# A change to a kernel

A Trainium2 kernel in raw Bass. Each change is traced through the code before it is run; then its result is given, and at the end why.

## The inputs

From the reference program:

~~~python
D_MODEL = 1024
BATCH = 1
SEQ = 256
DEPTH = 2
D_CONV = D_MODEL // 2
D_POOL = D_MODEL // 2
CONV_K = 31
POOL_WINDOWS = (2, 4, 8, 16)
N_POOL_GROUPS = len(POOL_WINDOWS)
POOL_GROUP = D_POOL // N_POOL_GROUPS
POOL_OUT_GROUP = D_MODEL // N_POOL_GROUPS
N_BRANCHES = 2
D_IN = 2 * D_CONV + D_POOL + N_BRANCHES * D_MODEL
N_EXPERT_GROUPS = 4
EXPERTS_PER_GROUP = 8
N_EXPERTS = N_EXPERT_GROUPS * EXPERTS_PER_GROUP
TOP_K = 2
D_EXPERT = D_MODEL // 4
N_MOD = 6
EPS = 1e-6
HEAD_DIM = 64
DIFF_HEADS = 4
DIFF_VDIM = 2 * HEAD_DIM
SB_HEADS = 8
DIFF_WIDTH = DIFF_HEADS * DIFF_VDIM
SB_WIDTH = SB_HEADS * HEAD_DIM
MIX_WIDTH = DIFF_WIDTH + SB_WIDTH
DIFF_QK = DIFF_HEADS * 2 * HEAD_DIM
SB_QK = SB_HEADS * HEAD_DIM
IN_WIDTH = 2 * DIFF_QK + DIFF_WIDTH + 2 * SB_QK + SB_WIDTH
Q_BLOCK = 128
PEER_HEADS = 8
N_KEYS = 128
N_EXPERTS_2 = N_KEYS * N_KEYS
PEER_TOPK = 16
HALF_Q = 128
QUERY_DIM = 2 * HALF_Q
TOKEN_CHUNK = 128
DEEPNORM_ALPHA = (2.0 * DEPTH) ** 0.25
LN_EPS = 1e-5
def setup_inputs(seed=0):
    out = dict(first_inputs(seed))
    for name, value in second_inputs(seed + 1).items():
        if name != "x":
            out[name + "_2"] = value
    return out
def setup_inputs(seed=0):
    import zlib
    import numpy as np
    out = dict(_drawn_inputs(seed))
    spreads = {}
    factors = {'conv_b': 3.312,
     'conv_ln_g': 2.701,
     'conv_ln_b': 4.582,
     'b_conv_out': 3.813,
     'b_router_group': 4.485,
     'b_router_expert': 4.693,
     'subln_g_2': 5.442}
    for name, (base, spread) in spreads.items():
        noise = np.random.default_rng([zlib.crc32(name.encode()), seed]).standard_normal(out[name].shape)
        drawn = base * np.exp(spread * noise) if base else spread * noise
        out[name] = __import__('jax').numpy.asarray(drawn.astype(out[name].dtype))
    for name, factor in factors.items():
        out[name] = (out[name] * factor).astype(out[name].dtype)
    return out
~~~

## The kernel

This version passes the check below. Parts that the changes do not touch are left out, as marked.

~~~python
import math
from contextlib import ExitStack
import concourse.bass as bass
import numpy as np
from concourse import mybir
F32 = mybir.dt.float32
BF16 = mybir.dt.bfloat16
F32R = mybir.dt.float32r
U32 = mybir.dt.uint32
I32 = mybir.dt.int32
ALU = mybir.AluOpType
ACT = mybir.ActivationFunctionType
AX = mybir.AxisListType
P = 128
D = 1024
T = 256
L = 2
KC = D // P
TH = T // P
CK = 31
DCONV = 512
CC = DCONV // P
# ... lines 23 to 25 left out
TOP = 2
EPS1, EPS2 = 1e-6, 1e-5
HD = 64
DH, SH = 4, 8
PH, PTOP, NK = 8, 16, 128
# ... lines 31 to 34 left out
SLOTS = 3
TILE = 2048
# ... lines 37 to 40 left out
J_CONV = J_POOL + POOL_T
J_OUT = J_CONV + CONV_T
# ... lines 43 to 49 stand in the diff
J_U = J_KEY + KEY_T
J_V = J_U + U_T
TILES2 = J_V + U_T
TILES = L * (TILES1 + TILES2)
LIN2_T = IN2_T + WO_T + WQ_T
# ... lines 55 to 61 stand in the diff
MOE_ORDER = []
for _p in range(MOE_PAIRS + 1):
# ... lines 64 to 66 left out
MOE_ROUNDS = len(MOE_ORDER) // MOE_SLOTS
AT_TOKEN, AT_WEIGHT, AT_EXPERT, AT_N = 0, 1, 2, 32
# ... lines 69 to 72 left out
ADA_SLOTS = 4
ADA_STEP = 2
assert ADA_GROUPS * 4 * ADA_N == 6 * D
# ... lines 76 to 81 stand in the diff
UN_WO, UN_WQ, UN_SC, UN_U = 12, 16, 24, 32
UNITS2 = UN_U + U_T
# ... lines 84 to 86 left out
def columns(parts):
    at, out = 0, {}
# ... lines 89 to 92 left out
COL1, NCOL1 = columns([("norm_g", KC), ("b_ada", 6 * KC), ("conv_w", CC * CK), ("conv_b", CC),
                       ("ln_g", CC), ("ln_b", CC), ("b_out", KC), ("pool_scale", KC), ("ffn_g", KC),
                       ("router_w", KC * NR), ("router_b", NR)])
COL2, NCOL2 = columns([("subln_g", 1), ("keep", 1), ("lambda_init", 1), ("ln1_g", KC), ("ln1_b", KC),
                       ("ln2_g", KC), ("ln2_b", KC), ("lam_q", 2 * HD), ("lam_k", 2 * HD)])
COLC, NCOLC = columns([("final_g", KC), ("c", KC)])
def program(nc, w_ada, wstream, w_moe, x_in, params1, params2, consts, inv_count, out):
    ctx = ExitStack()
    with ctx:
        def sb(name, shape, dt=F32):
            return ctx.enter_context(nc.sbuf_tensor(name, shape, dt))
        def sem(name):
            return ctx.enter_context(nc.semaphore(name))
        slot = [sb(f"slot{i}", [P, TILE]) for i in range(SLOTS)]
        w_hi = [sb(f"w_hi{i}", [P, HALF], F32R) for i in range(2)]
        w_lo = [sb(f"w_lo{i}", [P, HALF], F32R) for i in range(2)]
        arena = sb("arena", [P, NK, T])
        xT = sb("xT", [P, KC, T])
        iota = sb("iota", [P, 2 * T])
        ident = sb("ident", [P, P])
# ... lines 113 to 140 stand in the diff
        act_lo = [x_parts[:, 1, b, :] for b in range(2)]
        def par(t, cols, name):
# ... lines 143 to 146 left out
        def flat(at, n):
            return arena[:, at:at + n, :].rearrange("p a b -> p (a b)")
# ... lines 149 to 159 left out
        PPAD = [flat(77 + 5 * i, 5)[:, 0:CC * (T + 16)].rearrange("p (c t) -> p c t", c=CC) for i in range(4)]
        PLD = area(97, 4)
# ... lines 162 to 170 left out
        PICK = flat(16, 8).rearrange("p (q h s) -> p q h s", q=TOP, h=TH)
        XS = flat(24, 18).rearrange("p (k s) -> p k s", k=KC)
# ... lines 173 to 179 stand in the diff
        Y_HI, Y_LO = w_lo[0], w_lo[1]
        DQ, DK, SQT, SKT = area(0, 4), area(4, 4), area(8, 4), area(12, 4)
        DV = flat(16, 4).rearrange("p (h n) -> p h n", h=TH)
        SV = flat(20, 4).rearrange("p (h n) -> p h n", h=TH)
# ... lines 184 to 186 left out
        ATT = [area(40 + i, 1) for i in range(2)]
# ... lines 188 to 198 left out
        LN_STD, LN_SCALE, LN_SHIFT = (flat(8, 1)[:, 40 + 8 * i:42 + 8 * i] for i in range(3))
# ... lines 200 to 219 left out
        acc = ctx.enter_context(nc.psum_tensor("acc", [P, 4, 512], F32))
        duo = ctx.enter_context(nc.psum_tensor("duo", [P, 2, 512], F32))
        lin = [ctx.enter_context(nc.psum_tensor(f"lin{i}", [P, 512], F32))[:, :] for i in range(LB - 1)]
# ... lines 223 to 229 left out
        slot_free = [sem(f"slot_free{i}") for i in range(SLOTS)]
# ... lines 231 to 249 left out
        values_done = sem("values_done")
        lin_free = sem("lin_free")
        stat_in, stat_out = sem("stat_in"), sem("stat_out")
        var_ready, std_ready = sem("var_ready"), sem("std_ready")
        h_ready = sem("h_ready")
# ... lines 255 to 261 stand in the diff
        tok_turned, tok_hi, tok_lo = sem("tok_turned"), sem("tok_hi"), sem("tok_lo")
# ... lines 263 to 269 stand in the diff
        y_lo_ready, spread_done = sem("y_lo_ready"), sem("spread_done")
# ... lines 271 to 275 left out
        sc_done, smax_ready, e_ready = sem("sc_done"), sem("smax_ready"), sem("e_ready")
        att_ready, tr_done, tr_out = sem("att_ready"), sem("tr_done"), sem("tr_out")
# ... lines 278 to 281 left out
        spv_done, spv_hi, mixt_hi = sem("spv_done"), sem("spv_hi"), sem("mixt_hi")
# ... lines 283 to 290 stand in the diff
        final_ready, stored = sem("final_ready"), sem("stored")
# ... lines 292 to 300 left out
        def _(sp):
# ... lines 302 to 308 left out
            def block1_tile(l, j):
                s = j % SLOTS
                turn = l * (TILES1 // SLOTS) + j // SLOTS
                sp.wait_ge(slot_free[s], turn + 1)
                sp.dma_start(slot[s][:, :], wstream[turn * SLOTS + s]).then_inc(w_loaded[s], 16)
            def stream(first, n):
                with sp.Fori(0, n) as i:
                    for s in range(SLOTS):
                        sp.wait_ge(slot_free[s], first + i + 1)
                        sp.dma_start(slot[s][:, :], wstream[(first + i) * SLOTS + s]).then_inc(w_loaded[s], 16)
# ... lines 319 to 328 stand in the diff
                for n in range(first, first + ADA_SLOTS):
                    ada_tile(n)
                for j in range(SLOTS, TILES1):
                    block1_tile(l, j)
                    at = first + ADA_SLOTS + ADA_STEP * (j - SLOTS)
                    for n in range(at, min(at + ADA_STEP, last)):
                        ada_tile(n)
# ... lines 336 to 353 stand in the diff
            pool.dma_start(xT[:, :, :], x_in[:, :, :]).then_inc(x_loaded, 16)
            pool.dma_start(par1[:, 0:NCOL1], params1[0]).then_inc(par1_loaded, 16)
            pool.dma_start(invc[:, :, :], inv_count[:, :, :]).then_inc(inv_loaded, 16)
# ... lines 357 to 408 left out
        def _(pe):
# ... lines 410 to 419 left out
            def linear(count, j, rhs, unit, base_unit):
# ... lines 421 to 428 left out
                last.then_inc(slot_free[j % SLOTS], 1)
            for s in range(SLOTS):
                pe.sem_inc(slot_free[s], 1)
            for s in range(MOE_SLOTS):
                pe.sem_inc(moe_free[s], 1)
            pe.sem_inc(half_done, 2)
# ... lines 435 to 441 stand in the diff
            zero_row = zeros[:, 0:1].to_broadcast([P, 512])
# ... lines 443 to 445 left out
            def close_acc(done):
                for b in range(4):
                    last = mm(acc[:, b, :], zeros[:, :], zero_row, start=False, stop=True)
                last.then_inc(done, 1)
            def half_tile(rings, c, j0, pairs, outs, closed, x_low=None, x_first=False):
                pe.wait_ge(hi_ready, pairs * 2 + c + 1)
                hi, lo = w_hi[c % 2], w_lo[c % 2]
                def add(out_, w, x, start, stop):
                    a, b = (x, w) if x_first else (w, x)
                    return mm(out_, a, b, start=start, stop=stop)
                for out_, terms in outs:
                    for i, (cols_, x) in enumerate(terms):
                        add(out_, hi[:, cols_], x[0], start=(closed and i == 0), stop=False)
                if x_low is not None:
                    pe.wait_ge(*x_low)
                for out_, terms in outs:
                    for cols_, x in terms:
                        last = add(out_, hi[:, cols_], x[1], start=False, stop=False)
                last.then_inc(hi_used, 1)
                if c % 2 == 0:
                    pe.wait_ge(split_ready, pairs + c // 2 + 2)
                else:
                    j = j0 + c // 2
                    pe.wait_ge(slot_free[j % SLOTS], rings + j // SLOTS + 2)
                for out_, terms in outs:
                    for i, (cols_, x) in enumerate(terms):
                        last = add(out_, lo[:, cols_], x[0], start=False, stop=(closed and i == len(terms) - 1))
                last.then_inc(half_done, 1)
            def gather_bank(k):
                return acc[:, k % 7, :] if k % 7 < 4 else lin[k % 7 - 4]
            def whole_x(k):
                return slice(k * P, (k + 1) * P), (x_hi[:, k, :], x_lo[:, k, :])
# ... lines 478 to 650 left out
            with pe.Fori(0, L) as l:
                rings = l * (TILES2 // SLOTS) + L * (TILES1 // SLOTS)
                units = l * UNITS2 + BASE2
                stat0 = l * 4 + (L * 4 + 1)
                pairs = l * PAIRS2
                def split_linear(t):
# ... lines 657 to 684 stand in the diff
                    return slice((hh % 2) * HD, (hh % 2 + 1) * HD)
                def sb_scores(hh):
                    if hh >= 2:
                        pe.wait_ge(zs_ready, l * SH + hh - 1)
                    bank, r, c = sb_bank[hh % 2], sb_rows(hh), hh // 2
                    mm(bank[:, 0:T], SKT[r, c, 0:P], SQT[r, c, :], start=True, stop=True)
                    mm(bank[:, T:SW], SKT[r, c, P:T], SQT[r, c, P:T], start=True, stop=True).then_inc(z_done, 1)
                def sb_sums(hh):
# ... lines 693 to 698 left out
                    mm(bank[:, T:SW], later[:, :], LS[:, hh, T:SW], start=True, stop=True).then_inc(sums_done, 1)
                def sb_values(w4):
                    for q in range(2):
                        pe.wait_ge(ww_ready, l * (SH // 2) + (2 * w4 + q + 1))
                        for hh in (4 * w4 + 2 * q, 4 * w4 + 2 * q + 1):
                            o, c = sb_bank[w4][sb_rows(hh), :], hh // 2 % 2
                            mm(o[:, c * T:(c + 1) * T], SV[:, 0, hh * HD:(hh + 1) * HD], WW[:, hh, 0:T],
                               start=True, stop=False)
# ... lines 707 to 713 stand in the diff
                for d in range(8):
                    b, h = divmod(d, DH)
# ... lines 716 to 721 stand in the diff
                    for kb in range(b + 1):
                        last = nc.tensor.transpose(lin[d % 2][:, kb * P:(kb + 1) * P],
# ... lines 724 to 729 stand in the diff
                    last = mm(o[:, P:T], DV[:, 1, h * P:(h + 1) * P], ATT_T[:, h, 1, P:T], start=False, stop=True)
# ... lines 731 to 776 left out
                pe.wait_ge(lin_free, units + UN_SC + LB)
                w = loaded(rings, J_KEY)[:, :].rearrange("p (s n) -> p s n", s=HP)
                for s in range(8):
                    th, q = divmod(s, 4)
                    pe.wait_ge(lin_free, units + UN_SC + s + 1)
                    for a in range(4):
                        hp = 4 * q + a
                        last = mm(lin[(UN_SC + s) % LB][:, a * P:(a + 1) * P], QT[:, hp, th * P:(th + 1) * P],
# ... lines 785 to 798 stand in the diff
                        a = q * TH + th
# ... lines 800 to 821 stand in the diff
                    for a in range(2):
                        outs = token_outs(lambda th: (act_hi[a][:, th * P:(th + 1) * P],
# ... lines 824 to 833 left out
        def _(act):
            A = nc.scalar.activation
            def gather_bank(k):
# ... lines 837 to 843 stand in the diff
                act.wait_ge(hi_used, number + c + 1)
                if c % 2 == 0:
                    act.wait_ge(split_ready, pairs + c // 2 + 1)
                else:
                    act.wait_ge(slot_free[(j - 1) % SLOTS], rings + (j - 1) // SLOTS + 2)
# ... lines 849 to 854 stand in the diff
                act.wait_ge(half_done, number + 2)
            def unit1(l, u):
# ... lines 857 to 867 left out
                return lin[u % LB]
            def unit2(l, u):
# ... lines 870 to 877 stand in the diff
                    tile_through(count, J_KEY)
                return lin[u % LB]
            def root(value, src, dst):
                act.wait_ge(var_ready, value)
                A(dst, src, ACT.Sqrt).then_inc(std_ready, 1)
            act.sem_inc(lin_free, LB)
# ... lines 884 to 972 left out
            with act.Fori(0, L) as l:
                units = l * UNITS2 + BASE2
                rings = l * (TILES2 // SLOTS) + L * (TILES1 // SLOTS)
# ... lines 976 to 991 stand in the diff
                    root(L * 3 + 1 + l * 2 + n + 1, LN_STD, LN_STD)
                    act.wait_ge(ln_scaled, l * 2 + n + 1)
                    A(ZN[:, 1, :], acc[:, 2:4, :].rearrange("p b n -> p (b n)"), ACT.Identity,
                      scale=LN_SCALE[:, 1:2], bias=LN_SHIFT[:, 1:2]).then_inc(far_ready, 1)
                    g, b = par(par2, COL2, name_g), par(par2, COL2, name_b)
                    for k in range(KC):
                        act.wait_ge(ln_turned, l * 8 + n * 4 + k // 2 + 1)
                        last = A(xT[:, k, :], turned_bank(k // 2)[:, k % 2 * T:(k % 2 + 1) * T], ACT.Identity,
                                 scale=g[:, k:k + 1], bias=b[:, k:k + 1])
# ... lines 1001 to 1012 left out
                def move(d):
                    b, h = divmod(d, DH)
                    act.wait_ge(tr_done, l * 8 + d + 1)
                    A(ATT_T[:, h, 0:b + 1, b * P:(b + 1) * P],
                      lin[d % 2][:, 0:(b + 1) * P].rearrange("p (k q) -> p k q", k=b + 1),
                      ACT.Copy).then_inc(tr_out, 1)
                def sb_decay(hh):
                    act.wait_ge(zs_ready, l * SH + hh + 1)
                    A(LS[:, hh], ZS[:, hh], ACT.Abs)
# ... lines 1022 to 1026 left out
                def sb_weights(q):
                    pair = slice(2 * q, 2 * q + 2)
                    act.wait_ge(wl_ready, l * SH + (2 * q + 2))
                    A(WW[:, pair], WW[:, pair], ACT.Exp).then_inc(ww_ready, 1)
                for d in range(8):
                    soft(d)
# ... lines 1033 to 1040 stand in the diff
                for q in range(2):
                    last = A(DSQ[:, 2 * q:2 * q + 2], lin[q][:, :].rearrange("p (c t) -> p c t", c=2), ACT.Square)
# ... lines 1043 to 1046 left out
                A(DRS, accT[:, 0:4, :], ACT.Ln, scale=1.0 / (2 * HD), bias=EPS_COL).then_inc(dln_ready, 1)
                act.drain()
                A(DRS, DRS, ACT.Exp, scale=-0.5).then_inc(drs_ready, 1)
                for q in range(4):
                    sb_weights(q)
                for w4 in range(2):
# ... lines 1053 to 1061 stand in the diff
                        high_part(rings, 2 * (J_WQ + j) + 2, 0, pairs)
                        high_part(rings, 2 * (J_WQ + j) + 3, 0, pairs)
                    else:
                        high_part(rings, 0, J_U, pairs + LIN2_T)
                    A(QT[:, 2 * j:2 * j + 2], unit2(l, UN_WQ + j)[:, :].rearrange("p (c t) -> p c t", c=2),
                      ACT.Copy).then_inc(lin_free, 1)
# ... lines 1068 to 1073 left out
                def gelu(j, i):
                    halves_done(pairs * 2 + i * 6 + (2 * j + 2))
                    A(arena[:, bass.ds(i * 6 + 2 * j, 2), :],
                      lin[(UN_U + j) % LB][:, :].rearrange("p (c t) -> p c t", c=2), ACT.Gelu).then_inc(lin_free, 1)
                def u_steps(i):
                    for s in range(SLOTS):
                        high_part(rings + i, 2 * s + 1, J_U, pairs + i * 3)
                        high_part(rings + i, 2 * s + 2, J_U, pairs + i * 3)
                        gelu(s, i)
# ... lines 1083 to 1088 left out
                A(BE, BE, ACT.Exp).then_inc(be_ready, 1)
                gelu_table()
# ... lines 1091 to 1119 stand in the diff
            act.wait_ge(final_ready, 1)
# ... lines 1121 to 1123 left out
        def _(dve):
            V = nc.vector
            TT, TS, STT = V.tensor_tensor, V.tensor_scalar, V.scalar_tensor_tensor
# ... lines 1127 to 1148 left out
            def low_part(c, j, number, arena_col=None):
                dve.wait_ge(hi_ready, number + c + 1)
                if arena_col is not None:
                    TT(act_lo[c % 2].unsqueeze(1), arena[:, bass.ds(arena_col, 1), :], act_hi[c % 2].bitcast(F32).unsqueeze(1),
                       ALU.subtract).then_inc(act_lo_ready, 1)
                dve.wait_ge(half_done, number + c + 1)
                TT(w_lo[c % 2][:, :], slot[j % SLOTS][:, (c % 2) * HALF:(c % 2 + 1) * HALF], w_hi[c % 2][:, :].bitcast(F32),
                   ALU.subtract).then_inc(slot_free[j % SLOTS] if c % 2 else split_ready, 1)
# ... lines 1157 to 1472 left out
            def ln_split(done):
                for j in range(4):
                    dve.wait_ge(x_chunks, done + j + 1)
                    last = split_x(xT, slice(2 * j, 2 * j + 2))
                return last
            with dve.Fori(0, L) as l:
                units = l * UNITS2 + BASE2
                stat0 = l * 4 + (L * 4 + 1)
                root0 = l * 2 + (L * 3 + 1)
# ... lines 1482 to 1488 stand in the diff
                TT(LAM_PRODUCTS, lq, par(par2, COL2, "lam_k"), ALU.mult)
# ... lines 1490 to 1499 left out
                def shifted(d):
                    b, h = divmod(d, DH)
# ... lines 1502 to 1508 stand in the diff
                    V.tensor_reduce(rsm[:, a:a + 2], s[:, :, 0:kv], AX.X, ALU.max)
                    dve.drain()
                    TS(rsm[:, a:a + 2], rsm[:, a:a + 2], -1.0, None, ALU.mult).then_inc(smax_ready, 1)
                def combined(d):
                    b, h = divmod(d, DH)
                    kv = (b + 1) * P
# ... lines 1515 to 1528 left out
                def sb_softplus(q):
                    pair = slice(2 * q, 2 * q + 2)
                    dve.wait_ge(l1_ready, l * (SH // 2) + (q + 1))
                    STT(LS[:, pair], ZS[:, pair], 0.0, LS[:, pair], ALU.max, ALU.add).then_inc(sp_ready, 1)
# ... lines 1533 to 1536 left out
                for d in range(8):
                    shifted(d)
# ... lines 1539 to 1544 stand in the diff
                sb_softplus(1)
# ... lines 1546 to 1558 left out
                TT(x_lo[:, 0:4, :], MIXT[:, 0:4], x_hi[:, 0:4, :].bitcast(F32), ALU.subtract).then_inc(mixt_split, 1)
                for w4 in range(2):
                    dve.wait_ge(spv_hi, l * 2 + w4 + 1)
                    c = slice(4 + 2 * w4, 6 + 2 * w4)
# ... lines 1563 to 1569 stand in the diff
                for c in range(2 * J_WQ + 2, 2 * LIN2_T):
                    low_part(c, c // 2, number)
                number = l * (2 * PAIRS2) + 2 * LIN2_T
# ... lines 1573 to 1649 left out
                for th in range(TH):
                    TT(picks[:, 2, th, :].rearrange("p (h j) -> p h j", h=PH), BE[:, th],
# ... lines 1652 to 1685 stand in the diff
                for c in range(U_T // SLOTS * 6, 2 * U_T):
# ... lines 1687 to 1691 left out
def kernel(**inputs):
# ... lines 1693 to 1705 left out
    at = 0
    def put(t):
        nonlocal at
        stream[at:at + t.shape[0], :, 0:t.shape[2]] = t
        at += t.shape[0]
    def halved(t):
        return t.reshape(-1, P, KC, 2, P).transpose(0, 1, 3, 2, 4).reshape(-1, P, TILE)
    for l in range(L):
        put(k_tiles(f["w_in"][l], [0, 2, 1, 3] + list(range(4, 14))))
        put(f["pool_w"][l].transpose(1, 0, 2).reshape(1, P, -1))
        put(f["w_conv_out"][l].reshape(CC, P, 2, 512).transpose(2, 1, 0, 3).reshape(2, P, -1))
# ... lines 1717 to 1723 stand in the diff
        u = f["expert_u_2"][l].reshape(P, U_T, 2, KC, P)
# ... lines 1725 to 1728 left out
    par1 = np.stack([np.concatenate([
# ... lines 1730 to 1764 left out
~~~

## The check

Each version is built for the chip and then run in the instruction-level simulator with its race detector on. The run must end, and the outputs must be finite and agree with the reference within bounds. A version can fail by a data race, a semaphore race, a deadlock, NaN or inf, wrong values, a read of memory that it has not written, or a refusal by the build. The simulator fills memory that was never written with NaN and refuses most reads of bytes that still belong to an earlier tile. The race detector takes semaphore waits and drains, with what follows from them, as order. Queue order serves between TensorE's matmuls and transposes, except in the row-tile case below; on another engine it does not order a compute instruction's write after an earlier compute instruction's read, whatever the distance. It also counts as data races, when nothing orders them, two engines on one PSUM bank and 32-partition quadrant, reads included; two matmuls from different row tiles of one tiling mode into one bank and quadrant; and two Pool instructions in which different Q7 cores both read or both write the same 16 partitions, the cores being counted from each operand's start partition. A wait on an engine's compute instruction covers its earlier compute instructions. Most reads of SBUF or PSUM bytes last written under another tensor's name are refused, padding included.

## Change 1, to the kernel above

~~~diff
--- before.py
+++ after.py
@@ -43,7 +43,8 @@
 TILES1 = J_OUT + OUT_T
 MEAN_AT, VAR_AT = 10, 12
 IN2_T, WO_T, WQ_T, KEY_T, U_T = 12, 4, 8, 1, NK // 2
-VALUE_TILES = (4, 5, 10, 11)
+QK_T = 8
+VALUE_TILES = range(QK_T, IN2_T)
 J_WO = IN2_T
 J_WQ = J_WO + WO_T
 J_KEY = J_WQ + WQ_T
@@ -55,7 +56,9 @@
 PAIRS2 = LIN2_T + 2 * U_T
 CAP = 64
 WINDOWS = 2 * T + CAP
-MOE_SLOTS = 9
+MOE_SLOTS = 13
+MOE_HOME, MOE_RING, MOE_X = 9, 2, 2
+assert MOE_HOME + MOE_RING + MOE_X == MOE_SLOTS
 OVER = 7
 STEPS = NE + OVER
 MOE_PAIRS = (STEPS + 1) // 2
@@ -76,6 +79,17 @@
 assert TILES1 % SLOTS == 0 and TILES2 % SLOTS == 0
 HEAD = 13
 G4 = T // 4
+HOTS = 2
+C_TAIL = 2 * SLOTS * HEAD
+C_GATES = C_TAIL + 3
+GROUPS_AT = {}
+for _g in range(G4):
+    GROUPS_AT.setdefault(C_GATES + _g // 4 * 3 + (0, 1, 2, 2)[_g % 4], []).append(_g)
+assert max(GROUPS_AT) == 2 * U_T
+def tokens_gated(tile):
+    return 4 * sum(len(gs) for c, gs in GROUPS_AT.items() if c <= 2 * tile + 2)
+def columns_filled(c):
+    return (c - 3) // 2 * 2 + 2
 LB = 3
 UN_POOL, UN_CONV, UN_OUT, UN_ROUT = 14, 18, 22, 26
 UNITS1 = 27
@@ -113,28 +127,28 @@
         ones = sb("ones", [P, P])
         later = sb("later", [P, P])
         zeros = sb("zeros", [P, P], BF16)
-        par1 = sb("par", [P, max(NCOL1, NCOL2)])
+        par1 = sb("par", [P, max(NCOL1, NCOL2 + T)])
         par2 = par1
         cst = sb("cst", [P, NCOLC])
         c_act = sb("c_act", [P, KC])
-        c_wide = sb("c_wide", [P, KC, 32])
         mods = sb("mods", [P, L * 6 * KC])
         mod = sb("mod", [P, 6 * KC])
         gain = sb("gain", [P, 2 * KC])
-        picksT = sb("picksT", [P, 3, T])
-        invc = sb("invc", [P, CC, T])
-        attr = sb("attr", [P, TH, TOP, AT_N])
+        slotsT = iota[:, P:3 * P].bitcast(BF16).rearrange("p (q t) -> p q t", q=2)
+        gatesT = par1[:, NCOL2:NCOL2 + T]
         expect = sb("expect", [P, MOE_PAIRS])
         table = sb("table", [P, STEPS + 1 + OVER + 1], I32)
         slot_w = sb("slot_w", [P, 2])
         lamb = sb("lamb", [P, 16])
         rsm = sb("rsm", [P, 16])
         REGION = nc.sbuf_usable_end // 32 * 32 - 4 * 2 * KC * T
-        assert nc.sbuf_base <= REGION
         x_parts = nc.alloc_sbuf_tensor_at("x_parts", [P, 2, KC, T], F32R, offset=REGION)
-        HOTS = 3
-        hot = nc.alloc_sbuf_tensor_at("hot", [P, HOTS, 2, 4, P], F32, offset=REGION)
-        gated_hot = nc.alloc_sbuf_tensor_at("gated_hot", [P, 2, 4, P], F32, offset=REGION + 4 * HOTS * 8 * P)
+        SHARED = REGION - 4 * HOTS * 8 * P
+        assert nc.sbuf_base <= SHARED
+        hot = nc.alloc_sbuf_tensor_at("hot", [P, HOTS, 2, 4, P], F32, offset=SHARED)
+        invc = nc.alloc_sbuf_tensor_at("invc", [P, CC, T], F32, offset=SHARED)
+        c_wide = nc.alloc_sbuf_tensor_at("c_wide", [P, KC, 32], F32, offset=SHARED + 4 * CC * T)
+        attr = nc.alloc_sbuf_tensor_at("attr", [P, TH, TOP, AT_N], F32, offset=SHARED + 4 * (CC * T + KC * 32))
         ada_home = nc.alloc_sbuf_tensor_at("ada_home", [P, 2, TILE], F32, offset=REGION)
         x_hi, x_lo = x_parts[:, 0], x_parts[:, 1]
         act_hi = [x_parts[:, 0, b, :] for b in range(2)]
@@ -173,7 +187,8 @@
         XW = [flat(42 + 4 * b, 4).rearrange("p (k s) -> p k s", k=KC) for b in range(2)]
         XA = flat(50, 3)[0:AT_N, 0:WINDOWS]
         RT2 = flat(53, 3)
-        moe_slot = [flat(56 + 8 * i, 8) for i in range(MOE_SLOTS)]
+        moe_slot = [flat(56 + 8 * i, 8) for i in range(MOE_HOME)] + [slot[i][:, :] for i in range(MOE_RING)]
+        moe_slot += [ada_home[:, i, :] for i in range(MOE_X)]
         XTOK = [x_parts[:, q].rearrange("p k t -> p (k t)") for q in range(2)]
         PICKS = w_hi[0][:, :].rearrange("p (h s) -> p h s", h=TH)
         SPREAD = [w_hi[1][:, b * T:(b + 1) * T] for b in range(2)]
@@ -255,7 +270,7 @@
         pooled_ready, mixed_ready = sem("pooled_ready"), sem("mixed_ready")
         cvn_ready, cvs_ready = sem("cvn_ready"), sem("cvs_ready")
         h2_ready = sem("h2_ready")
-        h2_split, mixt_split, x3_split = sem("h2_split"), sem("mixt_split"), sem("x3_split")
+        mixt_split, x3_split = sem("mixt_split"), sem("x3_split")
         rl_ready, re_ready = sem("rl_ready"), sem("re_ready")
         moe_loaded = [sem(f"moe_loaded{i}") for i in range(MOE_SLOTS)]
         moe_free = [sem(f"moe_free{i}") for i in range(MOE_SLOTS)]
@@ -263,7 +278,7 @@
         onehot_ready, counted = sem("onehot_ready"), sem("counted")
         picks_ready, attr_done, attr_out = sem("picks_ready"), sem("attr_done"), sem("attr_out")
         gathered, gather_out = sem("gathered"), sem("gather_out")
-        table_made, over_ready, ring_open = sem("table_made"), sem("over_ready"), sem("ring_open")
+        table_made, over_ready = sem("table_made"), sem("over_ready")
         window_ready, gu_done, silu_done = sem("window_ready"), sem("gu_done"), sem("silu_done")
         act_ready, turned, act_t_ready = sem("act_ready"), sem("turned"), sem("act_t_ready")
         spread_ready, y_done, y_hi_ready = sem("spread_ready"), sem("y_done"), sem("y_hi_ready")
@@ -283,8 +298,9 @@
         bl_ready, be_ready = sem("bl_ready"), sem("be_ready")
         routed = sem("routed")
         ptr_done, ptr_out = sem("ptr_done"), sem("ptr_out")
-        hot_ready, scaled_hot = sem("hot_ready"), sem("scaled_hot")
+        hot_ready, scaled_hot, applied = sem("hot_ready"), sem("scaled_hot"), sem("applied")
         g_done, gated = sem("g_done"), sem("gated")
+        gelu_ready = sem("gelu_ready")
         acc_done, ln_scaled = sem("acc_done"), sem("ln_scaled")
         near_ready, far_ready = sem("near_ready"), sem("far_ready")
         ln_turned, x_chunks = sem("ln_turned"), sem("x_chunks")
@@ -319,10 +335,16 @@
             def expert_tile(l, i, at):
                 s = i % MOE_SLOTS
                 sp.wait_ge(moe_free[s], l * MOE_ROUNDS + i // MOE_SLOTS + 1)
+                if i < MOE_SLOTS and s >= MOE_HOME + MOE_RING:
+                    sp.wait_ge(gather_out, l * KC + KC)
+                elif i < MOE_SLOTS and s >= MOE_HOME:
+                    sp.wait_ge(slot_free[s - MOE_HOME], (l + 1) * (TILES1 // SLOTS) + 1)
                 sp.dma_start(moe_slot[s], w_moe[at]).then_inc(moe_loaded[s], 16)
             for l in range(L):
                 first, last = ada_range(l)
                 for j in range(SLOTS):
+                    if l >= 1 and j < MOE_RING:
+                        sp.wait_ge(moe_free[MOE_HOME + j], l * MOE_ROUNDS + 1)
                     block1_tile(l, j)
                 if l >= 1:
                     sp.wait_ge(moe_out, l)
@@ -336,18 +358,18 @@
                 for s in range(ADA_SLOTS):
                     sp.wait_ge(ada_free[s], last // ADA_SLOTS + 1)
                 sp.wait_ge(mixed_ready, l + 1)
-                sp.sem_inc(ring_open, 1)
                 first_over = MOE_AT[NE, 0]
                 for i, (step, q) in enumerate(MOE_ORDER):
                     if i == first_over:
                         sp.wait_ge(over_ready, l + 1)
-                        sp.sem_inc(ring_open, 1)
                     if step < NE:
                         expert_tile(l, i, l * (3 * NE) + (3 * step + q))
                     else:
                         j = STEPS + 1 + step - NE
                         e = sp.value_load(table[0:1, j:j + 1], min_val=0, max_val=NE - 1)
                         expert_tile(l, i, (l * NE + e) * 3 + q)
+            for s in range(MOE_RING):
+                sp.wait_ge(moe_free[MOE_HOME + s], L * MOE_ROUNDS + 1)
             stream(L * (TILES1 // SLOTS), L * (TILES2 // SLOTS))
         @block.gpsimd
         def _(pool):
@@ -435,7 +457,6 @@
             pe.sem_inc(hi_used, 2)
             for s in range(ADA_SLOTS):
                 pe.sem_inc(ada_free[s], 1)
-            pe.sem_inc(g_done, 2)
             pe.wait_ge(consts_made, 1)
             pe.wait_ge(zeros_made, 1)
             pe.wait_ge(wide_ready, 1)
@@ -657,28 +678,31 @@
                     for n in range(2):
                         half_tile(rings, 2 * t + n, 0, pairs,
                                   [(lin[t % LB][:, n * T:(n + 1) * T], [whole_x(k) for k in range(KC)])], True)
-                def split_values(t):
-                    bank = lin[t % LB]
-                    mm(bank[:, :], zeros[:, :], zero_row, start=True, stop=False)
-                    for a in range(2):
-                        outs = [(bank[:, th * T:(th + 1) * T],
-                                 [(slice(k * T, (k + 1) * T),
-                                   [x_parts[:, q, 4 * a + k, th * P:(th + 1) * P] for q in range(2)])
-                                  for k in range(KC // 2)]) for th in range(TH)]
-                        half_tile(rings, 2 * t + a, 0, pairs, outs, False, x_first=True)
-                    mm(bank[:, :], zeros[:, :], zero_row, start=False, stop=True).then_inc(values_done, 1)
+                def value_half(v, a):
+                    bank = acc[:, 2 + v % 2, :]
+                    if a == 0:
+                        if v >= 2:
+                            pe.wait_ge(lin_free, units + (QK_T + v - 1 + LB))
+                        mm(bank, zeros[:, :], zero_row, start=True, stop=False)
+                    outs = [(bank[:, th * T:(th + 1) * T],
+                             [(slice(k * T, (k + 1) * T),
+                               [x_parts[:, q, 4 * a + k, th * P:(th + 1) * P] for q in range(2)])
+                              for k in range(KC // 2)]) for th in range(TH)]
+                    half_tile(rings, 2 * (QK_T + v) + a, 0, pairs, outs, False, x_first=True)
+                    if a == 1:
+                        mm(bank, zeros[:, :], zero_row, start=False, stop=True).then_inc(values_done, 1)
                 pe.wait_ge(alpha_made, 1)
                 pe.wait_ge(x2_ready, l + 1)
-                for j in range(IN2_T):
+                for j in range(QK_T):
                     pe.wait_ge(lin_free, units + j + 1)
-                    (split_values if j in VALUE_TILES else split_linear)(j)
+                    split_linear(j)
                 def scores(d):
                     b, h = divmod(d, DH)
                     if d >= 2:
                         pe.wait_ge(smax_ready, l * 8 + d - 1)
                     for m in range(2):
                         r = slice(m * HD, (m + 1) * HD)
-                        last = mm(acc[:, 2 * (d % 2) + m, 0:(b + 1) * P], DQ[r, h, b * P:(b + 1) * P],
+                        last = mm(acc[:, d % 2, m * T:m * T + (b + 1) * P], DQ[r, h, b * P:(b + 1) * P],
                                   DK[r, h, 0:(b + 1) * P], start=True, stop=True)
                     last.then_inc(sc_done, 1)
                 def sb_rows(hh):
@@ -707,7 +731,7 @@
                             last = mm(o[:, c * T + P:(c + 1) * T], SV[:, 1, hh * HD:(hh + 1) * HD],
                                       WW[:, hh, T:SW], start=False, stop=True)
                     last.then_inc(spv_done, 1)
-                pe.wait_ge(lin_free, units + IN2_T + LB)
+                pe.wait_ge(lin_free, units + QK_T + LB)
                 for d in range(2):
                     scores(d)
                     sb_scores(d)
@@ -716,6 +740,7 @@
                     if d + 2 < 8:
                         scores(d + 2)
                         sb_scores(d + 2)
+                    value_half(d // 2, d % 2)
                     pe.wait_ge(att_ready, l * 8 + d + 1)
                     if d >= 2:
                         pe.wait_ge(tr_out, l * 8 + d - 1)
@@ -724,6 +749,7 @@
                                                    ATT[d % 2][:, 0, kb * P:(kb + 1) * P], ident[:, :])
                     last.then_inc(tr_done, 1)
                 pe.wait_ge(tr_out, l * 8 + 8)
+                pe.wait_ge(lin_free, units + IN2_T + LB)
                 for h in range(DH):
                     o = lin[h // 2][:, h % 2 * T:(h % 2 + 1) * T]
                     mm(o, DV[:, 0, h * P:(h + 1) * P], ATT_T[:, h, 0, :], start=True, stop=False)
@@ -785,14 +811,14 @@
                                   w[:, hp, :], start=True, stop=True)
                     last.then_inc(slot_free[J_KEY % SLOTS] if s == 7 else part_done, 1)
                 pairs_u = pairs + LIN2_T
-                def u_tile(j, i):
-                    pe.wait_ge(lin_free, units + i * SLOTS + (UN_U + j + 1))
-                    for a in range(2):
-                        half_tile(rings + i, 2 * j + a, J_U, pairs_u + i * SLOTS,
-                                  [(lin[(UN_U + j) % LB][:, a * T:(a + 1) * T], [whole_x(k) for k in range(KC)])], True)
+                def u_half(c, i):
+                    out_ = lin[(UN_U + c // 2) % LB][:, c % 2 * T:(c % 2 + 1) * T]
+                    half_tile(rings + i, c, J_U, pairs_u + i * SLOTS, [(out_, [whole_x(k) for k in range(KC)])], True)
                 with pe.Fori(0, HEAD) as i:
                     for s in range(SLOTS):
-                        u_tile(s, i)
+                        pe.wait_ge(lin_free, units + i * SLOTS + (UN_U + s + 1))
+                        u_half(2 * s, i)
+                        u_half(2 * s + 1, i)
                 pe.wait_ge(routed, l + 1)
                 for q in range(3):
                     for th in range(TH):
@@ -800,22 +826,20 @@
                         last = nc.tensor.transpose(acc[:, 2 + a // 4, (a % 4) * P:(a % 4 + 1) * P],
                                                    picks[:, q, th, :], ident[:, :])
                 last.then_inc(ptr_done, 1)
-                with pe.Fori(HEAD, U_T // SLOTS) as i:
-                    for s in range(SLOTS):
-                        u_tile(s, i)
-                u_tile(U_T - 1, 0)
-                def gate_group(g, i):
-                    n = l * G4 + i * 6 + g
-                    pe.wait_ge(scaled_hot, n + 1)
+                def gate_group(g):
+                    pe.wait_ge(scaled_hot, l * G4 + (g + 1))
+                    if g >= 4:
+                        pe.wait_ge(applied, l * G4 + (g - 3))
                     for t in range(4):
-                        last = mm(acc[:, g % HOTS, t * P:(t + 1) * P], gated_hot[:, g % 2, t, :],
+                        last = mm(acc[:, g % 4, t * P:(t + 1) * P], hot[:, g % HOTS, 0, t, :],
                                   hot[:, g % HOTS, 1, t, :], start=True, stop=True)
                     last.then_inc(g_done, 1)
-                with pe.Fori(0, G4 // 6) as i:
-                    for g in range(6):
-                        gate_group(g, i)
-                for g in range(G4 // 6 * 6, G4):
-                    gate_group(g, 0)
+                for c in range(C_TAIL, 2 * U_T):
+                    if c % 2 == 0:
+                        pe.wait_ge(lin_free, units + (UN_U + c // 2 + 1))
+                    u_half(c % 6, c // 6)
+                    for g in GROUPS_AT.get(c + 1, []):
+                        gate_group(g)
                 pe.wait_ge(gated, l + 1)
                 residual()
                 def v_tile(j, i):
@@ -837,7 +861,7 @@
                 return acc[:, k % 7, :] if k % 7 < 4 else lin[k % 7 - 4]
             def tile_through(rings, j):
                 act.wait_ge(slot_free[j % SLOTS], rings + j // SLOTS + 2)
-            def high_part(rings, c, j0, pairs, arena_col=None):
+            def high_part(rings, c, j0, pairs, arena_col=None, final=None):
                 j = j0 + c // 2
                 number = pairs * 2
                 act.wait_ge(w_loaded[j % SLOTS], (rings + j // SLOTS + 1) * 16)
@@ -849,6 +873,8 @@
                 last = A(w_hi[c % 2][:, :], slot[j % SLOTS][:, (c % 2) * HALF:(c % 2 + 1) * HALF], ACT.Copy)
                 if arena_col is not None:
                     act.wait_ge(half_done, number + c + 1)
+                    if final is not None:
+                        act.wait_ge(gated, final)
                     last = A(act_hi[c % 2].unsqueeze(1), arena[:, bass.ds(arena_col, 1), :], ACT.Copy)
                 last.then_inc(hi_ready, 1)
             def halves_done(number):
@@ -870,8 +896,6 @@
                 count = l * (TILES2 // SLOTS) + L * (TILES1 // SLOTS)
                 if UN_SC <= u < UN_SC + 7:
                     act.wait_ge(part_done, l * PARTS2 + (L * PARTS1 + u - UN_SC + 1))
-                elif u in VALUE_TILES:
-                    act.wait_ge(values_done, l * len(VALUE_TILES) + VALUE_TILES.index(u) + 1)
                 elif u < UN_SC:
                     halves_done(l * (2 * PAIRS2) + (2 * u + 2))
                 else:
@@ -976,16 +1000,17 @@
                 pairs = l * PAIRS2
                 high_part(rings, 0, 0, pairs)
                 high_part(rings, 1, 0, pairs)
-                for j in range(IN2_T):
+                for j in range(QK_T):
                     high_part(rings, 2 * j + 2, 0, pairs)
                     high_part(rings, 2 * j + 3, 0, pairs)
-                    bank = unit2(l, j)[:, :].rearrange("p (c t) -> p c t", c=2)
                     which, half = divmod(j, 2)
-                    if which in (2, 5):
-                        dst = (DV if which == 2 else SV)[:, :, half * T:(half + 1) * T]
-                    else:
-                        dst = {0: DQ, 1: DK, 3: SQT, 4: SKT}[which][:, 2 * half:2 * half + 2]
-                    A(dst, bank, ACT.Copy).then_inc(lin_free, 1)
+                    A((DQ, DK, SQT, SKT)[which][:, 2 * half:2 * half + 2],
+                      unit2(l, j)[:, :].rearrange("p (c t) -> p c t", c=2), ACT.Copy).then_inc(lin_free, 1)
+                def values_out(v):
+                    act.wait_ge(values_done, l * len(VALUE_TILES) + (v + 1))
+                    which, half = divmod(v, 2)
+                    A((DV, SV)[which][:, :, half * T:(half + 1) * T],
+                      acc[:, 2 + v % 2, :].rearrange("p (c t) -> p c t", c=2), ACT.Copy).then_inc(lin_free, 1)
                 act.wait_ge(lam_in, l + 1)
                 A(lamb[:, 2:4], lamb[:, 0:2], ACT.Exp).then_inc(lam_exp, 1)
                 def ln_normalized(n, name_g, name_b):
@@ -1033,8 +1058,12 @@
                     sb_decay(d)
                     if d >= 1:
                         move(d - 1)
+                        high_part(rings, 2 * QK_T + d + 1, 0, pairs)
+                    if d >= 2 and d % 2 == 0:
+                        values_out(d // 2 - 1)
                 act.drain()
                 sb_log(0)
+                values_out(3)
                 move(7)
                 sb_log(1)
                 act.wait_ge(dpv_done, l + 1)
@@ -1053,9 +1082,8 @@
                     act.wait_ge(spv_done, l * 2 + w4 + 1)
                     A(x_hi[:, 4 + 2 * w4:6 + 2 * w4], sb_bank[w4][:, :].rearrange("p (c t) -> p c t", c=2),
                       ACT.Copy).then_inc(spv_hi, 1)
-                for j in range(WO_T):
-                    high_part(rings, 2 * (J_WO + j) + 2, 0, pairs)
-                    high_part(rings, 2 * (J_WO + j) + 3, 0, pairs)
+                for c in range(2 * J_WO + 1, 2 * J_WQ + 2):
+                    high_part(rings, c, 0, pairs)
                 ln_normalized(0, "ln1_g", "ln1_b")
                 for j in range(WQ_T):
                     if j < WQ_T - 1:
@@ -1091,29 +1119,34 @@
                 with act.Fori(HEAD - 1, HEAD) as i:
                     u_steps(i)
                 act.wait_ge(ptr_done, l + 1)
-                A(picksT[:, 0:2, :], acc[:, 2, :].rearrange("p (q t) -> p q t", q=2), ACT.Copy)
-                A(picksT[:, 2, :], acc[:, 3, 0:T], ACT.Copy).then_inc(ptr_out, 1)
-                with act.Fori(HEAD, U_T // SLOTS) as i:
-                    u_steps(i)
-                high_part(rings, 2 * U_T - 1, J_U, pairs)
-                gelu(U_T - 1, 0)
-                def scale_group(g, i):
-                    n = l * G4 + i * 6 + g
-                    act.wait_ge(hot_ready, n + 1)
-                    act.wait_ge(g_done, n + 1)
+                A(slotsT, acc[:, 2, :].rearrange("p (q t) -> p q t", q=2), ACT.Copy)
+                A(gatesT, acc[:, 3, 0:T], ACT.Copy).then_inc(ptr_out, 1)
+                def gelu_parts(t):
+                    done = tokens_gated(t)
+                    bank = lin[(UN_U + t) % LB][:, :].rearrange("p (c t) -> p c t", c=2)
+                    halves_done(pairs * 2 + 2 * t + 2)
+                    if done > 0:
+                        last = A(bank[:, :, 0:done], bank[:, :, 0:done], ACT.Gelu)
+                    if done < T:
+                        last = A(arena[:, 2 * t:2 * t + 2, done:T], bank[:, :, done:T], ACT.Gelu)
+                    last.then_inc(gelu_ready, 1)
+                def scale_group(g):
+                    act.wait_ge(hot_ready, l * G4 + (g + 1))
                     for t in range(4):
-                        last = A(gated_hot[:, g % 2, t, :], hot[:, g % HOTS, 0, t, :], ACT.Identity,
-                                 scale=picksT[:, 2, bass.ds(i * 24 + (4 * g + t), 1)])
+                        last = A(hot[:, g % HOTS, 0, t, :], hot[:, g % HOTS, 0, t, :], ACT.Identity,
+                                 scale=gatesT[:, 4 * g + t:4 * g + t + 1])
                     last.then_inc(scaled_hot, 1)
-                with act.Fori(0, G4 // 6) as i:
-                    for g in range(6):
-                        scale_group(g, i)
-                for g in range(G4 // 6 * 6, G4):
-                    scale_group(g, 0)
-                act.wait_ge(gated, l + 1)
+                for c in range(C_TAIL, 2 * U_T):
+                    if c + 1 < 2 * U_T:
+                        high_part(rings, c + 1, J_U, pairs)
+                    if c % 2 == 0 and c > C_TAIL:
+                        gelu_parts(c // 2 - 1)
+                    for g in GROUPS_AT.get(c + 1, []):
+                        scale_group(g)
+                gelu_parts(U_T - 1)
                 with act.Fori(0, U_T // SLOTS) as i:
                     for c in range(2 * SLOTS):
-                        high_part(rings + i, c, J_V, pairs + i * 3 + U_T, i * 6 + c)
+                        high_part(rings + i, c, J_V, pairs + i * 3 + U_T, i * 6 + c, l + 1 if c == 0 else None)
                 for c in range(U_T // SLOTS * 6, 2 * U_T):
                     high_part(rings, c, J_V, pairs + U_T, c)
                 ln_normalized(1, "ln2_g", "ln2_b")
@@ -1482,7 +1515,7 @@
                 def moved2(u):
                     dve.wait_ge(lin_free, units + u + 1 + LB)
                 number = l * (2 * PAIRS2)
-                for c in range(2 * IN2_T + 2):
+                for c in range(2 * QK_T + 1):
                     low_part(c, c // 2, number)
                 dve.wait_ge(par2_loaded, l * 16 + 16)
                 lq = par(par2, COL2, "lam_q")
@@ -1502,7 +1535,7 @@
                     kv = (b + 1) * P
                     s = SCO[d % 2]
                     dve.wait_ge(sc_done, l * 8 + d + 1)
-                    STT(s[:, :, 0:kv], acc[:, 2 * (d % 2):2 * (d % 2) + 2, 0:kv], HD ** -0.5,
+                    STT(s[:, :, 0:kv], acc[:, d % 2, :].rearrange("p (m t) -> p m t", m=2)[:, :, 0:kv], HD ** -0.5,
                         ALIBI[:, h, b, 0:kv].unsqueeze(1).to_broadcast([P, 2, kv]), ALU.mult, ALU.add)
                     dve.drain()
                     a = 4 * (d % 2)
@@ -1539,6 +1572,7 @@
                     sb_scaled(d)
                     if d >= 1:
                         combined(d - 1)
+                    low_part(2 * QK_T + 1 + d, QK_T + (d + 1) // 2, number)
                 combined(7)
                 dve.drain()
                 sb_softplus(0)
@@ -1563,7 +1597,7 @@
                     last = TT(x_lo[:, c, :], sb_bank[w4][:, :].rearrange("p (c t) -> p c t", c=2),
                               x_hi[:, c, :].bitcast(F32), ALU.subtract)
                 last.then_inc(mixt_split, 1)
-                for c in range(2 * J_WO + 2, 2 * J_WQ + 2):
+                for c in range(2 * J_WO + 1, 2 * J_WQ + 2):
                     low_part(c, c // 2, number)
                 ln_statistics(l * 2 + 1, root0 + 1)
                 ln_split(l * 8).then_inc(x3_split, 1)
@@ -1652,34 +1686,43 @@
                        BS[:, th].unsqueeze(2).to_broadcast([P, PH, PTOP]), ALU.mult)
                 dve.drain().then_inc(routed, 1)
                 low_part(HEAD_C, J_U + HEAD_C // 2, number)
-                with dve.Fori(HEAD, U_T // SLOTS) as i:
-                    for c in range(2 * SLOTS):
-                        low_part(c, J_U + c // 2, number + i * 6)
-                for c in range(U_T // SLOTS * 6, 2 * U_T):
-                    low_part(c, J_U + c // 2, number)
-                def hot_rows(g, i):
-                    at = bass.ds(i * 24 + 4 * g, 4)
+                def hot_rows(g):
                     TT(hot[:, g % HOTS], iota[:, 0:P].unsqueeze(1).unsqueeze(1).to_broadcast([P, 2, 4, P]),
-                       picksT[:, 0:2, at].unsqueeze(3).to_broadcast([P, 2, 4, P]), ALU.is_equal)\
+                       slotsT[:, :, 4 * g:4 * g + 4].unsqueeze(3).to_broadcast([P, 2, 4, P]), ALU.is_equal)\
                         .then_inc(hot_ready, 1)
-                def apply_gates(g, i):
-                    dve.wait_ge(g_done, l * G4 + i * 6 + g + 3)
-                    a = arena[:, :, bass.ds(i * 24 + 4 * g, 4)]
-                    TT(a, a, acc[:, g % HOTS, :].rearrange("p (t n) -> p n t", t=4), ALU.mult)
-                dve.wait_ge(ptr_out, l + 1)
-                dve.wait_ge(lin_free, units + UNITS2 + LB)
-                V.memset(lamb[:, 8:9], 0.0)
-                for g in range(HOTS):
-                    hot_rows(g, 0)
-                with dve.Fori(0, G4 // 6) as i:
-                    for g in range(6):
-                        apply_gates(g, i)
-                        hot_rows(g + HOTS, i)
-                for g in range(G4 // 6 * 6, G4):
-                    apply_gates(g, 0)
-                    if g + HOTS < G4:
-                        hot_rows(g + HOTS, 0)
-                dve.drain().then_inc(gated, 1)
+                def apply_gates(g, filled):
+                    dve.wait_ge(g_done, l * G4 + (g + 1))
+                    a = arena[:, :, 4 * g:4 * g + 4]
+                    gate = acc[:, g % 4, :].rearrange("p (t n) -> p n t", t=4)
+                    last = TT(a[:, 0:filled], a[:, 0:filled], gate[:, 0:filled], ALU.mult)
+                    if filled < NK:
+                        last = V.tensor_copy(a[:, filled:NK], gate[:, filled:NK])
+                    last.then_inc(applied, 1)
+                def gated_columns(t):
+                    dve.drain()
+                    dve.wait_ge(gelu_ready, l * (U_T - C_TAIL // 2) + (t - C_TAIL // 2 + 1))
+                    done = tokens_gated(t)
+                    if done > 0:
+                        a = arena[:, 2 * t:2 * t + 2, 0:done]
+                        bank = lin[(UN_U + t) % LB][:, :].rearrange("p (c t) -> p c t", c=2)
+                        TT(a, a, bank[:, :, 0:done], ALU.mult).then_inc(lin_free, 1)
+                    else:
+                        dve.sem_inc(lin_free, 1)
+                for c in range(C_TAIL, 2 * U_T + 2):
+                    if c < 2 * U_T:
+                        low_part(c, J_U + c // 2, number)
+                    if c == C_TAIL:
+                        dve.wait_ge(ptr_out, l + 1)
+                        for g in range(HOTS):
+                            hot_rows(g)
+                    if c % 2 == 1 and c >= C_TAIL + 3:
+                        gated_columns((c - 3) // 2)
+                    for g in GROUPS_AT.get(c, []):
+                        apply_gates(g, columns_filled(c))
+                        if g + HOTS < G4:
+                            hot_rows(g + HOTS)
+                    if c == 2 * U_T:
+                        dve.drain().then_inc(gated, 1)
                 with dve.Fori(0, U_T // SLOTS) as i:
                     for c in range(2 * SLOTS):
                         low_part(c, J_V + c // 2, number + i * 6 + 2 * U_T, i * 6 + c)
@@ -1717,7 +1760,7 @@
         put(k_tiles(f["w_out"][l]))
     for l in range(L):
         t = k_tiles(f["w_in_2"][l])
-        put(np.stack([t[j] if j in VALUE_TILES else halved(t[j])[0] for j in range(IN2_T)]))
+        put(np.stack([halved(t[j])[0] for j in (0, 1, 2, 3, 6, 7, 8, 9)] + [t[j] for j in (4, 5, 10, 11)]))
         put(f["w_o_2"][l].reshape(WO_T, 2, P, D).transpose(0, 2, 1, 3).reshape(WO_T, P, -1))
         put(halved(k_tiles(f["w_query_2"][l])))
         put(f["sub_keys_2"][l].transpose(3, 0, 1, 2).reshape(1, P, -1))
~~~

### Trace

1. Hunks in order.
- Constants: `QK_T = 8`, `MOE_SLOTS = 13`, `HOTS = 2`, `C_TAIL = 78`, `C_GATES = 81`, `GROUPS_AT`, `tokens_gated`, `columns_filled`.
- SBUF: `slotsT` is a bf16 view of `iota[:, 128:384]`; `gatesT` sits in `par`; `hot` overlays `invc`, `c_wide`, `attr` at `SHARED`; `gated_hot` goes.
- `moe_slot` gains `slot[0:2]` and two `ada_home` rows.
- Semaphores: `h2_split` and `ring_open` go; `applied` and `gelu_ready` come.
- SP: new waits on `gather_out`, `slot_free`, `moe_free`.
- PE: the preset `g_done` +2 goes; value tiles move to `acc` banks 2 and 3; scores pack into bank `d % 2`; gate groups interleave with U halves.
- ACT: `values_out`, `gelu_parts`, in-place `scale_group`, `final` wait.
- DVE: `low_part` ranges, new score view, `apply_gates`, `gated_columns`.
- Host: tile order.

2. `GROUPS_AT`. g=0 goes to 81, g=1 to 82, g=2,3 to 83, g=4 to 84; g=60..63 go to 126, 127, 128, 128. The maximum is 128 = 2·64, so the assertion holds. PE and ACT take key `c + 1` for c=78..127; DVE takes key `c` for c=78..129. All 64 groups are covered on each engine.

3. Scores. Both `mm` of `scores(d)` now write `acc[:, d % 2, m * T:m * T + (b + 1) * P]`. For d=0: m=0 writes bank 0, columns 0:128, with `DQ[0:64]`, `DK[0:64]`; m=1 writes bank 0, columns 256:384, with `DQ[64:128]`, `DK[64:128]`. For d=5 the columns are 0:256 and 256:512 of bank 1. Before the change the bank was `2 * (d % 2) + m`, one bank for each m.
The operands start at partition 0 and at partition 64, each 64 rows deep. The Trainium skill, TensorE: Matmul & The Clock Gate, states that the row tile follows the start partition of the operands, so these are two row tiles of one tiling mode. Both outputs cover 128 partitions, all four quadrants of the bank.
Does anything order them? The loop `for m in range(2)` holds only the slice and the `mm`; `then_inc(sc_done, 1)` follows the second. The wait `smax_ready >= l*8 + d - 1` stands before both and concerns DVE. The Trainium skill, PSUM — Partial Sum Buffer, says that different row tiles cannot use one bank at once, that software must synchronise them, and that two such writes into one bank and quadrant raise the collision. The check counts this pair as a data race and gives queue order no weight across row tiles. The conflict appears at `scores(0)`, layer 0 of the second block, on every schedule.

4. Zero region of the same pair. The second `start=True` clears the bits of the whole bank, not the data. Each matmul is a closed group of one, so m=0's columns stay readable for the `STT` view `(m t)` with t=256. Values are not at stake here.

5. `sb_scores` as a neighbour. Both of its matmuls for one `hh` use the same rows `sb_rows(hh)` and the bank `sb_bank[hh % 2]`; consecutive heads change rows and bank together. The definition of `sb_bank` is left out, so an overlap with `acc` banks 2 and 3 cannot be tested.

6. Earlier places: MoE slots. `MOE_PAIRS = (NE + 8) // 2`; the body of `MOE_ORDER` and `NE` are left out, so the remainder of `len(MOE_ORDER)` by 13 is not formed. Slots 9 and 10 wait `slot_free >= (l + 1) * (TILES1 // SLOTS) + 1`: preset 1 plus one for each used tile, meaning the last block-1 tile is consumed. For l=1 the ring reload waits `moe_free[9 + j] >= MOE_ROUNDS + 1`, the last round freed. The stream waits `L * MOE_ROUNDS + 1`. These counts match. Slots 11 and 12 overlay `x_parts` under the name `ada_home` and wait `gather_out >= l*8 + 8`; the readers of `XTOK` and the next writers of `x_parts` are left out.

7. Removed `ring_open` and `h2_split`. The diff drops both increments of `ring_open` and shows no dropped wait; a leftover use would sit in left-out lines. Nothing printed names either.

8. Value halves. `lin_free` counts: preset 3, then units. `values_out(v)` is unit 8+v and brings the count to `units + 12 + v`. For v=2 PE waits `units + 8 + 1 + 3 = units + 12`, met by `values_out(0)`, the reader of bank 2. For v=3 it waits `units + 13`, the reader of bank 3. Before the DV matmuls it waits `units + 15`, all four copies. ACT issues `values_out(0)` at d=2, after `soft(2)` and `move(1)`; PE needs it at d=4. No cycle.
`high_part` indices: the QK loop reaches c=17, d=1..7 give 18..24, the next loop starts at `2 * J_WO + 1 = 25`. `low_part`: 0..16, then 17..24, then 25. PE half 16+d needs high 16+d and low 16+d: low 16 is early, low 17 is at DVE d=0, high 18 at ACT d=1 after `move(0)`, which needs PE d=0. High 18 waits `hi_used` from half 16, also PE d=0. The chain advances.
Host order: tiles 0,1 DQ; 2,3 DK; 6,7 SQT; 8,9 SKT; 4,5 DV; 10,11 SV, as `which` reads them.

9. `hot` ring. `hot_rows(g + 2)` follows `apply_gates(g)`, which waits `g_done >= l*64 + g + 1`; that matmul group waited `scaled_hot` for g, so ACT's and PE's uses of slot `g % 2` are over. `gate_group(g)` for g≥4 waits `applied >= g - 3`, the read of bank `g % 4` by group g−4. Groups 2 and 3 overwrite banks 2 and 3 after `scaled_hot`, which ACT raises after its `ptr_out` copies of those banks. `hot` is written by DVE under its own name before any read.

10. Gate bookkeeping. At c=81, `gated_columns(39)` runs first with `tokens_gated(39) = 0`; `columns_filled(81) = 80` covers tiles 0..39. For t=40, keys ≤82 give 8 tokens; `gated_columns(40)` at c=83 precedes groups 2,3, whose `filled = 82` reads columns 80,81 written by `gelu_parts(40)` for tokens 8..255. For t=63, 256 tokens; at c=128 `filled = 126`, columns 126,127 are copied and multiplied at c=129, after `gated` is raised. `final` guards only c=0 of the ring; column 126 is read after `half_done` waits that depend on later DVE `low_part` increments, which cover it.

11. `slotsT` holds indices 0..127, exact in bf16. It overwrites `iota[:, 128:384]` only in block 2; whether layer 1 reads those columns is in left-out lines.

12. Weighing. Steps 8 to 10 close. Steps 5, 6, 7 and 11 rest on unseen lines and give no printed fault. Step 3 is certain on every schedule: two row tiles write one bank and all quadrants with no wait between them. Unless an unseen MoE line fails earlier, the run should stop with a data race at `scores(0)`.

Verdict before the run: it fails with a data race (chance of passing: 6 in 100).

### Result

The version failed with a data race.

~~~text
PsumBankConflict: PSUM bank conflict (core 0): PE WRITE(acc) and the earlier PE WRITE(acc) both use PSUM bank 0, partitions 0-31, and nothing orders them: the earlier instruction is PE instruction #3216 and engine PE is only synchronized with PE instructions through #3215. PSUM collision: two Tensor Engine matmuls from different row tiles (stationary operands at SBUF partitions 0 and 64, tiling mode 64x128) write the same PSUM bank quadrant (partitions 0-127 and 0-127) without ordering. The PE array runs different row tiles of one tiling mode concurrently; on trn2 this is NRT error 1004 (PSUM_COLLISION) at 4 or more fp32 columns per matmul and silently wrong sums at 1-2 columns.
Prior Instruction I-5672 :  PE Matmult wait:S[lin_free]>=R[PE_tmp_5669] out=[dt.float32@acc_set:[[2048, 128], [1, 128]]] in=[dt.float32@arena_set+1024:[[32768, 64], [1, 128]], dt.float32@arena_set:[[32768, 64], [1, 128]]] start_tensor_calc=True stop_tensor_calc=True tile_size=(64, 128) tile_position=(0, 0) 
Current Instruction I-5673 :  PE Matmult out=[dt.float32@acc_set+256:[[2048, 128], [1, 128]]] in=[dt.float32@arena_set+2098176:[[32768, 64], [1, 128]], dt.float32@arena_set+2097152:[[32768, 64], [1, 128]]] start_tensor_calc=True stop_tensor_calc=True tile_size=(64, 128) tile_position=(64, 0)  update:S[sc_done]++1
~~~

## Trying a fix

Step 3 found this fault: PE #3216 and its successor, the matmuls of `scores(0)` from partitions 0 and 64 (mode 64x128), write `acc` bank 0. A bank for each `m` parts them, banks 2 and 3 stay with the values, and no semaphore is added.

~~~diff
--- before.py
+++ after.py
@@ -699,9 +699,9 @@
                 def scores(d):
                     b, h = divmod(d, DH)
-                    if d >= 2:
-                        pe.wait_ge(smax_ready, l * 8 + d - 1)
+                    if d >= 1:
+                        pe.wait_ge(smax_ready, l * 8 + d)
                     for m in range(2):
                         r = slice(m * HD, (m + 1) * HD)
-                        last = mm(acc[:, d % 2, m * T:m * T + (b + 1) * P], DQ[r, h, b * P:(b + 1) * P],
+                        last = mm(acc[:, m, 0:(b + 1) * P], DQ[r, h, b * P:(b + 1) * P],
                                   DK[r, h, 0:(b + 1) * P], start=True, stop=True)
                     last.then_inc(sc_done, 1)
@@ -1536,5 +1536,5 @@
                     s = SCO[d % 2]
                     dve.wait_ge(sc_done, l * 8 + d + 1)
-                    STT(s[:, :, 0:kv], acc[:, d % 2, :].rearrange("p (m t) -> p m t", m=2)[:, :, 0:kv], HD ** -0.5,
+                    STT(s[:, :, 0:kv], acc[:, 0:2, 0:kv], HD ** -0.5,
                         ALIBI[:, h, b, 0:kv].unsqueeze(1).to_broadcast([P, 2, kv]), ALU.mult, ALU.add)
                     dve.drain()
~~~

Bank 0 now receives only row tile 0 and bank 1 only row tile 64. Each `scores(d)` waits for `shifted(d - 1)`, the reader of both banks. At PE turn `d` that wait needs DVE's `low_part(17 + d)`, which needs halves through `15 + d`, all issued in earlier turns, so no cycle appears. The main risk is a second fault hidden by the early stop, in the interleaved gates or in left-out lines. Chance of passing: 74 in 100.

The patched version passed the check.

The run confirms that a bank for each `m` ends the race; the patched version was not run on a chip. It is a cure: values stay in banks 2 and 3, but the packing goes, and with it the overlap of `scores(d)` with the read of `scores(d - 1)`. Two phrases overreach: `if d >= 1:` exempts `scores(0)` from "Each", and "only row tile 64" holds among the scores, as `gate_group` also writes bank 1.

## Why change 1 failed

The rule comes from the Trainium skill, PSUM — Partial Sum Buffer: different row tiles of one tiling mode must not write one bank and quadrant at once, and software has to order them. The earlier passing kernel had the same unordered pair; the index `2 * (d % 2) + m` gave each row tile its own bank.

On a chip the same page reports error 1004 at 4 or more fp32 columns, and these matmuls write 128 or 256.

The trace in hindsight. Step 3 decided it, with the right cause, bank, columns and tile positions.

Steps 5, 6, 7 and 11 rested on left-out lines. The patched version keeps every other hunk of the change and passed, so the check found no fault in the MoE slots, the dropped semaphores, the value tiles in `acc` banks 2 and 3 beside `sb_bank`, the `hot` ring, the gates or `slotsT`. Step 8 found no cycle with the older wait on `smax_ready`; the later wait of the patch ran to the end as well. No second fault was named.

To carry over. When a change packs several matmul outputs into one PSUM bank, compare the start partitions of their operands: matmuls from different row tiles of one tiling mode (here 0 and 64) whose outputs share a bank and a 32-partition quadrant need an order between them, for example by a semaphore wait, even at disjoint columns; separate banks, as in the patch, avoid the need.
